# A change to a kernel

A Trainium2 kernel in raw Bass. Each change is traced through the code before it is run; then its result is given, and at the end why.

## The inputs

From the reference program:

~~~python
D_MODEL = 1024
BATCH = 1
SEQ = 256
DEPTH = 2
HEAD_DIM = 64
N_MEM = 256
MEM_HEADS = 4
CROSS_WIDTH = MEM_HEADS * HEAD_DIM
MIX_WIDTH = 12 * HEAD_DIM
ATTN_WIDTH = MIX_WIDTH + CROSS_WIDTH
EPS = 1e-6
NEG = -1e30
MLA_HEADS = 12
MLA_Q_RANK = 384
MLA_KV_RANK = 256
MLA_NOPE = 64
MLA_ROPE = 32
MLA_V = 64
MLA_QK = MLA_NOPE + MLA_ROPE
ROPE_THETA = 10000.0
Q_BLOCK = 128
MLA_IN = MLA_Q_RANK + MLA_KV_RANK + MLA_ROPE + CROSS_WIDTH
SWA_Q_HEADS = 12
SWA_KV_HEADS = 4
SWA_GROUP = SWA_Q_HEADS // SWA_KV_HEADS
WINDOW = 128
SWA_IN = (SWA_Q_HEADS + 2 * SWA_KV_HEADS) * HEAD_DIM + CROSS_WIDTH
D_FF = 4 * D_MODEL
N_MLA_LAYERS = (DEPTH + 1) // 2
N_SWA_LAYERS = DEPTH // 2
CHUNK = 64
CONV_WIDTH = D_MODEL // 2
LRU_WIDTH = D_MODEL // 2
CONV_GROUPS = CONV_WIDTH // HEAD_DIM
LRU_HEADS = LRU_WIDTH // HEAD_DIM
SHORT_CONV_K = 3
LRU_CONV_K = 4
RG_C = 8.0
SB_HEADS = D_MODEL // HEAD_DIM
D_FF_2 = ((8 * D_MODEL // 3 + 255) // 256) * 256
N_MOD = 6
def setup_inputs(seed=0):
    out = dict(first_inputs(seed))
    for name, value in second_inputs(seed + 1).items():
        if name != "x":
            out[name + "_2"] = value
    return out
def setup_inputs(seed=0):
    import zlib
    import numpy as np
    out = dict(_drawn_inputs(seed))
    spreads = {}
    factors = {'attn_norm_g': 6.198,
     'mem_norm_g': 8.0,
     'mla_q_norm_g': 8.0,
     'mla_kv_norm_g': 8.0,
     'swa_sinks': 14.894,
     'l0_mix_norm_2': 4.887,
     'l0_conv_b_b_2': 45.053,
     'l0_rg_a_b_2': 64.0,
     'l0_rg_x_b_2': 64.0,
     'l0_ffn_norm_2': 26.592,
     'l1_mix_norm_2': 149.292,
     'l1_q_norm_2': 200.0,
     'l1_k_norm_2': 200.0,
     'l1_ffn_norm_2': 37.253}
    for name, (base, spread) in spreads.items():
        noise = np.random.default_rng([zlib.crc32(name.encode()), seed]).standard_normal(out[name].shape)
        drawn = base * np.exp(spread * noise) if base else spread * noise
        out[name] = __import__('jax').numpy.asarray(drawn.astype(out[name].dtype))
    for name, factor in factors.items():
        out[name] = (out[name] * factor).astype(out[name].dtype)
    return out
~~~

## The kernel

This version passes the check below. Parts that the changes do not touch are left out, as marked.

~~~python
from contextlib import ExitStack
import math
import concourse.bass as bass
from concourse import mybir
F32 = mybir.dt.float32
F32R = mybir.dt.float32r
I32 = mybir.dt.int32
ALU = mybir.AluOpType
ACT = mybir.ActivationFunctionType
AX = mybir.AxisListType
P = 128
T = 256
NT = T // P
D = 1024
KD = D // P
# ... lines 16 to 19 left out
MLA_HEADS, QR, KVR, ROPE = 12, 384, 256, 32
# ... lines 21 to 25 left out
FF = 4 * D
GB = 256
SLOT = KD * BANK
# ... lines 29 to 41 left out
SHAPES = {"w_uq": (3, MLA_HEADS * QK), "w_ukv": (2, MLA_HEADS * 2 * HD), "swa": (KD, 384),
          "ffn_down0": (11, 256), "ffn_down1": (11, 256)}
SHAPE = [SHAPES.get(name, (KD, BANK)) for name, slots, _, _ in STREAM for _ in range(slots)]
SHAPE[FIRST_SLOT["w_in"] + 1] = (KD, QR + KVR + ROPE + CROSS - BANK)
# ... lines 46 to 52 left out
NORMS = [("mem", KD), ("attn0", KD), ("qn", 3), ("kvn", 2), ("mlp0", KD), ("attn1", KD), ("mlp1", KD),
         ("final", KD), ("mix0", KD), ("ffn0", KD), ("mix1", KD), ("ffn1", KD)]
MODULATED = {"mix0": (0, 0), "ffn0": (0, 1), "mix1": (1, 0), "ffn1": (1, 1)}
NORM_AT = {name: k for k, (name, _) in enumerate(NORMS)}
def squares(c):
    return 4 if c == KD else 1
def pieces(c):
    if c == KD:
        return [[0], [1], [2, 3], [4, 5], [6, 7]]
    return [list(range(a, min(a + 2, c))) for a in range(0, c, 2)]
NORM_SQ = [sum(squares(c) for name, c in NORMS[:k] if name != "mix0") for k in range(len(NORMS) + 1)]
SPLIT_NORMS = [c if name != "final" else 0 for name, c in NORMS]
NORM_PIECES = [sum(len(pieces(c)) for c in SPLIT_NORMS[:k]) for k in range(len(NORMS) + 1)]
ADA_GROUP = {"w_o0": 0, "up0": 1, "down0": 5, "swa": 9, "w_o1": 10, "up1": 11, "down1": 15, "gate_up0": 19}
HIDDEN_BEFORE = {"0": 0, "1": 16, "ffn0": 32, "ffn1": 43}
HEADS = [("mla", 0, h) for h in range(MLA_HEADS)] + [("cross", 0, h) for h in range(MEM_HEADS)] \
# ... lines 69 to 74 stand in the diff
    return hc % (MLA_HEADS + MEM_HEADS) % 3
def build(nc, a, out):
    ctx = ExitStack()
    with ctx:
        def sb(name, shape, dt=F32):
            return ctx.enter_context(nc.sbuf_tensor(name, shape, dt))
        def sem(name):
            return ctx.enter_context(nc.semaphore(name))
        raw = sb("raw", [P, 2, SLOT])
        w_hi = sb("w_hi", [P, 2, SLOT], F32R)
        w_lo = sb("w_lo", [P, 2, SLOT], F32R)
        ada_raw = sb("ada_raw", [P, 2, 2, BANK])
        xT = sb("xT", [P, KD, T])
        h_hi = sb("h_hi", [P, KD, T], F32R)
        gained_sq = nc.alloc_sbuf_tensor_at("gained_sq", [P, KD, T], F32, offset=nc.sbuf_base - 4 * KD * T)
        h_lo = sb("h_lo", [P, KD, T], F32R)
        h_full = nc.alloc_sbuf_tensor_at("h_full", [P, KD, T], F32, offset=nc.sbuf_base - 4 * KD * T)
# ... lines 92 to 99 left out
        modg = sb("modg", [P, 2, 2, KD])
# ... lines 101 to 110 left out
        silu_c = sb("silu_c", [P, KD])
# ... lines 112 to 116 left out
        def at(name, first, shape, dt=F32):
            return nc.alloc_sbuf_tensor_at(name, shape, dt, offset=arena_at + 4 * first)
        rows_mem = at("rows_mem", 3648, [P, NT, D])
        rows_x = at("rows_x", 5952, [P, NT, D])
        memT = at("memT", 8256, [P, KD, T])
        sq = at("sq", 10304, [P, KD, T])
# ... lines 123 to 139 left out
        sq_c = at("sq_c", 9792, [P, 3, T])
        cq_hi = at("cq_hi", 10560, [P, 3, T], F32R)
        cq_lo = at("cq_lo", 11328, [P, 3, T], F32R)
        ckv_hi = at("ckv_hi", 12096, [P, 2, T], F32R)
        ckv_lo = at("ckv_lo", 12608, [P, 2, T], F32R)
        cqT = at("cqT", 13120, [P, 3, T])
        ckvT = at("ckvT", 13888, [P, 2, T])
        rope_tmp = at("rope_tmp", 9792, [P, 4, NT, MLA_HEADS, HALF])
        inv_freq = at("inv_freq", 15936, [P, HALF])
        angle = at("angle", 15952, [P, 5, NT * HALF])
        o_rows0 = at("o_rows0", 5952, [P, NT, D])
# ... lines 151 to 156 stand in the diff
        qx1 = at("qx1", 2560, [P, 2, T])
        probs1 = at("probs1", 3072, [P, 3, BANK])
        probsT1 = at("probsT1", 8192, [P, 3, BANK])
        dist = at("dist", 4608, [P, 3 * P])
        alibi = at("alibi", 4992, [P, 2, 384])
        swa_kT_swapped = at("swa_kT_swapped", 12352, [P, 2, T])
        o_rows1 = at("o_rows1", 5760, [P, NT, D])
        conv_in = at("conv_in", 1024, [P, 4, T + 4])
# ... lines 165 to 177 left out
        sb_qT = at("sb_qT", 6144, [P, KD, T])
        sb_kT = at("sb_kT", 8192, [P, KD, T])
# ... lines 180 to 186 left out
        ps = ctx.enter_context(nc.psum_tensor("ps", [P, 8, BANK], F32))
        NORM_BANK, ADA_BANK = 6, 7
        GAINED_BANK = 5
        SCORE_BANKS, TURNED_BANKS = (2, 3, 0), (4, 5, 1)
        vec_loaded, mem_loaded, x_loaded, pos_loaded = sem("vec_loaded"), sem("mem_loaded"), sem("x_loaded"), sem("pos_loaded")
        rg_loaded = sem("rg_loaded")
        raw_loaded = [sem("raw_loaded0"), sem("raw_loaded1")]
        split_hi, split_lo = sem("split_hi"), sem("split_lo")
# ... lines 195 to 200 stand in the diff
        vec_cols, resid_ready = sem("vec_cols"), sem("resid_ready")
        norm_sq, norm_sum, norm_total = sem("norm_sq"), sem("norm_sum"), sem("norm_total")
        gained = sem("gained")
        norm_var, norm_y, norm_h, norm_hi, norm_lo = (sem("norm_var"), sem("norm_y"), sem("norm_h"),
                                                      sem("norm_hi"), sem("norm_lo"))
        lam_log, decay_rates, gqk_ready, dist_ready = sem("lam_log"), sem("decay_rates"), sem("gqk_ready"), sem("dist_ready")
        angles, sines, rope_done = sem("angles"), sem("sines"), sem("rope_done")
        scores, biased, exped, probs_turned, probs_copied, heads_done, o_copied = (
            sem("scores"), sem("biased"), sem("exped"), sem("probs_turned"), sem("probs_copied"),
            sem("heads_done"), sem("o_copied"))
        alibi_ready, sink_arg, sink_exp = sem("alibi_ready"), sem("sink_arg"), sem("sink_exp")
        mix_turned, mix_full, mix_hi, mix_lo = sem("mix_turned"), sem("mix_full"), sem("mix_hi"), sem("mix_lo")
        hid_sq, hid_hi, hid_lo = sem("hid_sq"), sem("hid_hi"), sem("hid_lo")
        xr_ready, gates, gates_out, decay, tanh_done, gain_sq, gain = (
            sem("xr_ready"), sem("gates"), sem("gates_out"), sem("decay"), sem("tanh_done"), sem("gain_sq"), sem("gain"))
        qk_sq, qk_var, qk_y, qk_scaled, qk_turned, qk_out = (
            sem("qk_sq"), sem("qk_var"), sem("qk_y"), sem("qk_scaled"), sem("qk_turned"), sem("qk_out"))
        z_ready, z_soft, sp_ready, sp_masked, u_ready, sums_ready, logw_ready, w_exped, w_masked = (
            sem("z_ready"), sem("z_soft"), sem("sp_ready"), sem("sp_masked"), sem("u_ready"), sem("sums_ready"),
            sem("logw_ready"), sem("w_exped"), sem("w_masked"))
        q_out, k_out, qk_banks = sem("q_out"), sem("k_out"), sem("qk_banks")
        out_copied, stored = [sem("out_copied0"), sem("out_copied1")], sem("stored")
# ... lines 223 to 228 left out
        def ring(buf, slot, kc, cols):
            return buf[:, slot, 0:kc * cols].rearrange("p (c n) -> p c n", c=kc)
        class Slot:
            def __init__(self, phase, j, i=None, step=0):
                n = FIRST_SLOT[phase] + j
                grow = (lambda per, first: first) if i is None else (lambda per, first: i * (step * per) + first)
                self.slot = n % 2
                self.first = n < 2
                self.kc, self.cols = SHAPE[n]
                self.words = self.kc * self.cols
# ... lines 239 to 243 left out
        def turn(phase, j, i=None, step=0):
            return FIRST_TURN[phase] + j if i is None else i * step + (FIRST_TURN[phase] + j)
# ... lines 246 to 258 left out
        for key, name in (("rga_b", "l0_rg_a_b_2"), ("rgx_b", "l0_rg_x_b_2")):
            load_rows(rows_a, a[name].rearrange("(c two) j -> c (two j)", two=2), COL_A[key])
# ... lines 261 to 264 left out
        for key, name in (("gq", "l1_q_norm_2"), ("gk", "l1_k_norm_2")):
            for half in range(2):
                vector_loads.append((rows_b[COL_B[key]:COL_B[key] + 1, half * HD:(half + 1) * HD],
                                     a[name].rearrange("(o d) -> o d", o=1)))
        @block.sync
        def _(sp):
            def load(s, src):
                if not s.first:
                    sp.wait_ge(split_lo, s.free)
                kc = s.kc
                to, cut = ring(raw, s.slot, kc, s.cols), kc // 2
                sp.dma_start(to[:, 0:cut, :], src[:, 0:cut, :]).then_inc(raw_loaded[s.slot], 16)
                sp.dma_start(to[:, cut:kc, :], src[:, cut:kc, :]).then_inc(raw_loaded[s.slot], 16)
# ... lines 278 to 291 left out
            def load_columns(phase, w, slots, order=None):
                for j in range(slots):
                    at_block = order[j] if order else j
                    load(Slot(phase, j), k_major(w)[:, :, at_block * BANK:(at_block + 1) * BANK])
            def load_mlp(l):
# ... lines 297 to 300 left out
                with sp.Fori(0, 2) as i:
                    for j in range(4):
                        load(Slot(f"down{l}", j, i, 4), w_down[:, j * KD:(j + 1) * KD, bass.ds(i * BANK, BANK)])
            def load_ffn(l):
                gate, up, down = (k_major(a[f"l{l}_ffn_w_{x}_2"]) for x in ("gate", "up", "down"))
                def load_pair(s, first):
                    both = ring(raw, s.slot, KD, 2 * GB)
                    sp.wait_ge(split_lo, s.free)
                    sp.dma_start(both[:, :, 0:GB], gate[:, :, bass.ds(first, GB)]).then_inc(raw_loaded[s.slot], 16)
                    sp.dma_start(both[:, :, GB:2 * GB], up[:, :, bass.ds(first, GB)]).then_inc(raw_loaded[s.slot], 16)
# ... lines 311 to 314 left out
                with sp.Fori(0, 4) as i:
                    for j in range(2):
                        load(Slot(f"ffn_down{l}", j, i, 2), down[:, j * 11:(j + 1) * 11, bass.ds(i * 256, 256)])
            load_columns("w_o0", a["w_o"][0], 2)
# ... lines 319 to 321 left out
            load_columns("w_o1", a["w_o"][1], 2)
# ... lines 323 to 335 left out
        def _(pool):
# ... lines 337 to 349 left out
            for f in range(HALF):
                last = nc.gpsimd.memset(inv_freq[:, f:f + 1], float(10000.0 ** (-(f * 2.0) / ROPE)))
            last.then_inc(consts, 1)
            ada = [k_major(a[f"l{l}_ada_w_2"]) for l in range(2)]
            def ada_load(l, slot, group, quarter, m):
                if not (isinstance(m, int) and m < 2):
                    pool.wait_ge(ada_step, m * 2 - 2)
                pool.dma_start(ada_raw[:, slot, :, :], ada[l][:, 2 * quarter:2 * quarter + 2, group])\
                    .then_inc(ada_loaded[slot], 16)
            def ada_loads(first, last):
                cut = 12 * (first // 12)
                with pool.Fori(first, last) as g:
# ... lines 362 to 364 left out
            def ada_pair(group, half):
                for u in range(2):
                    at_group = slice(group % 12 * BANK, (group % 12 + 1) * BANK)
                    ada_load(group // 12, u, at_group, 2 * half + u, 4 * group + 2 * half + u)
# ... lines 369 to 383 left out
            pool.wait_ge(parts_done, parts_through(FIRST_SLOT["lru_in"] - 1))
            step(nc.gpsimd.memset(rg_w[:, :, :, :], 0.0), 8)
            for g, w in enumerate((a["l0_rg_a_w_2"], a["l0_rg_x_w_2"])):
                for half in range(2):
                    pool.dma_start(rg_w[half * HD:(half + 1) * HD, g, :, half * HD:(half + 1) * HD],
                                   w.rearrange("(b two) i j -> two i b j", two=2)[half]).then_inc(rg_loaded, 16)
            ada_loads(19, 23)
            ada_pair(23, 1)
            pool.wait_ge(parts_done, parts_through(FIRST_SLOT["qkv"] - 1))
# ... lines 393 to 399 left out
            mask = strict[:, :].unsqueeze(1).to_broadcast([P, 2, P])
# ... lines 401 to 415 left out
        def wait_pair(eng, name, q):
# ... lines 417 to 420 left out
            elif name == "mix1":
                for b in range(2):
                    eng.wait_ge(acc_out[b], turn("ffn_down0", q) + 1)
            elif name in ("qn", "kvn"):
                wait_source(eng, name)
            else:
                phase = {"mlp0": "w_o0", "attn1": "down0", "mlp1": "w_o1", "final": "down1", "ffn0": "lru_out",
                         "ffn1": "sb_out"}[name]
                eng.wait_ge(acc_out[q % 2], turn(phase, q // 2) + 1)
        def wait_source(eng, name):
# ... lines 431 to 434 left out
            else:
                last = {"qn": turn("w_in", 0), "kvn": turn("w_in", 1), "mlp0": turn("w_o0", 1), "attn1": turn("down0", 1),
                        "mlp1": turn("w_o1", 1), "final": turn("down1", 1), "ffn0": turn("lru_out", 1),
                        "mix1": turn("ffn_down0", 3), "ffn1": turn("sb_out", 1), "out": turn("ffn_down1", 3)}[name]
                eng.wait_ge(acc_out[0], last + 1)
                eng.wait_ge(acc_out[1], last + 1)
# ... lines 441 to 449 left out
        def _(act):
            steps = [0]
            def link(ins):
                steps[0] += 1
                ins.then_inc(act_step, 1)
                act.wait_ge(act_step, steps[0])
            def split(s, halves=(0, 1)):
                act.wait_ge(raw_loaded[s.slot], s.loaded)
                if not s.first:
                    act.wait_ge(parts_done, s.used)
                for half in halves:
                    cut = slice(half * s.words // 2, (half + 1) * s.words // 2)
                    nc.scalar.activation(w_hi[:, s.slot, cut], raw[:, s.slot, cut], ACT.Copy).then_inc(split_hi, 1)
            def norm(name, used=None, before_parts=None, meanwhile=None):
# ... lines 464 to 485 left out
                if used is not None:
                    before_parts()
                    act.wait_ge(parts_done, used)
# ... lines 489 to 499 left out
            def acc(b, cols=BANK):
                return ps[:, b, 0:cols]
            def wait_part(s, b):
                act.wait_ge(parts_done, wait_count(s, b))
# ... lines 504 to 525 left out
            nc.scalar.activation(silu_c[:, :], col_a[:, COL_A["c"]:COL_A["c"] + KD], ACT.Silu).then_inc(sines, 1)
# ... lines 527 to 535 left out
            for g in range(3):
                act.wait_ge(parts_done, Slot("w_uq", 0).before + 2 * g + 1)
# ... lines 538 to 541 left out
            for g in range(3):
                act.wait_ge(parts_done, Slot("w_ukv", 0).before + 2 * g + 1)
# ... lines 544 to 579 left out
            def heads(first, last):
                for hc in range(first, last + 1):
                    if hc < last:
# ... lines 583 to 596 left out
            def mlp(l):
                norm(f"mlp{l}")
                split(Slot(f"up{l}", 1))
                for j in range(8):
                    s = Slot(f"up{l}", j)
                    for b in range(2):
# ... lines 603 to 606 left out
                        act.wait_ge(acc_out[b], turn(f"up{l}", j) + 1)
                        nc.scalar.activation(full, full, ACT.Square).then_inc(hid_sq, 1)
                        act.wait_ge(hid_sq, 16 * l + 2 * j + b + 1)
                        nc.scalar.activation(a_hi[:, at_pair, :], full, ACT.Copy).then_inc(hid_hi, 1)
                    split(Slot(f"up{l}", j + 2))
                for j in range(7):
                    split(Slot(f"down{l}", j + 2))
# ... lines 614 to 616 left out
            for j in range(4):
                wait_part(Slot("swa", j), 0)
                two = acc(0).rearrange("p (c t) -> p c t", c=2)
                if j < 2:
                    nc.scalar.activation(swa_qT[:, 3 * j:3 * j + 2, :], two, ACT.Copy, scale=-HD ** -0.5).then_inc(acc_out[0], 1)
                elif j == 2:
                    nc.scalar.activation(swa_kT_swapped[0:HD, :, :], two[HD:P], ACT.Copy)
                    nc.scalar.activation(swa_kT_swapped[HD:P, :, :], two[0:HD], ACT.Copy)
                    nc.scalar.activation(swa_kT[:, :, :], two, ACT.Copy).then_inc(acc_out[0], 1)
                else:
                    nc.scalar.activation(qx1[:, :, :], two, ACT.Copy, scale=-HD ** -0.5).then_inc(acc_out[0], 1)
# ... lines 628 to 664 left out
            act.wait_ge(parts_done, parts_through(FIRST_SLOT["lru_in"] + 4))
            for n, q in enumerate(LRU_PAIRS):
                if q < 2:
                    act.wait_ge(acc_out[q], turn("lru_in", 4) + 1)
# ... lines 669 to 674 left out
            def ffn(l):
# ... lines 676 to 678 left out
                for j in range(11):
# ... lines 680 to 682 left out
                    act.wait_ge(acc_out[1], turn(f"gate_up{l}", j) + 1)
                    nc.scalar.activation(a_hi[:, at_pair, :], a_full[:, at_pair, :], ACT.Copy).then_inc(hid_hi, 1)
# ... lines 685 to 694 left out
            def qk_rows(j):
                part, half = j // 2, j % 2
                for b in range(2):
# ... lines 698 to 701 left out
                    nc.scalar.activation(sb_rows[:, part, b, half * BANK:(half + 1) * BANK], acc(b), ACT.Copy).then_inc(acc_out[b], 1)
                    if part < 2:
                        if j >= 1:
                            act.wait_ge(qk_var, j)
                        act.wait_ge(acc_out[b], turn("qkv", j) + 1)
                        nc.scalar.activation(sb_sq[:, b, :], sb_rows[:, part, b, half * BANK:(half + 1) * BANK], ACT.Square).then_inc(qk_sq, 1)
# ... lines 708 to 750 left out
        def _(dve):
            steps = [0]
            def link(ins):
                steps[0] += 1
                ins.then_inc(dve_step, 1)
                dve.wait_ge(dve_step, steps[0])
            def split(s, halves=(0, 1)):
                for half in halves:
                    cut = slice(half * s.words // 2, (half + 1) * s.words // 2)
                    dve.wait_ge(split_hi, s.split + (half + 1))
                    nc.vector.tensor_tensor(w_lo[:, s.slot, cut], raw[:, s.slot, cut], w_hi[:, s.slot, cut].bitcast(F32),
# ... lines 762 to 771 left out
            def norm(name, used=None, summed=False, before_low=None, meanwhile=None):
# ... lines 773 to 776 left out
                if c == KD:
# ... lines 778 to 791 left out
                if name in gains:
                    cols, key, first = gains[name]
                    gain_of = lambda ch: cols[:, COL_A[key] + first + ch:COL_A[key] + first + ch + 1]
# ... lines 795 to 808 left out
                for q, chunks in enumerate(pieces(c)):
# ... lines 810 to 812 left out
                    if used is not None and q == 1:
                        before_low()
                        dve.wait_ge(parts_done, used)
# ... lines 816 to 822 left out
            def final_and_mix0():
# ... lines 824 to 845 left out
                def low(q):
                    dve.wait_ge(norm_hi, NORM_PIECES[k2] + q + 1)
                    for ch in pieces(KD)[q]:
# ... lines 849 to 854 left out
                for q, chunks in enumerate(pieces(KD)):
# ... lines 856 to 863 left out
                low(len(pieces(KD)) - 1)
            def wait_part(s, b):
                dve.wait_ge(parts_done, wait_count(s, b))
            def two(bank):
                return ps[:, bank, :].rearrange("p (c t) -> p c t", c=2)
            def sum_before(following, j, b):
                if (j, b) == (1, 0) and following:
                    sum_squares(following)
            def add_to_residual(phase, j, following=None):
                for b in range(2):
# ... lines 874 to 880 stand in the diff
                    wait_part(Slot(phase, j), b)
                    for ch in range(2):
                        x = xT[:, 4 * j + 2 * b + ch, :]
                        g = 16 + 4 * j + 2 * b + ch
                        ins = nc.vector.scalar_tensor_tensor(x, ps[:, b, ch * T:(ch + 1) * T], mod[:, l, g:g + 1], x,
                                                             ALU.mult, ALU.add)
                    ins.then_inc(acc_out[b], 1)
                    sum_before(following, j, b)
            for q in range(4):
                dve.wait_ge(turned, 1 + q)
                nc.vector.tensor_copy(memT[:, 2 * q:2 * q + 2, :], two(2 + q)).then_inc(unturned, 1)
# ... lines 892 to 921 left out
            def mem_values(l, values):
                wait_part(Slot("mem", l), 1)
                nc.vector.tensor_copy(values[:, :, :], two(1)).then_inc(acc_out[1], 1)
# ... lines 925 to 941 left out
            for g in range(3):
                dve.wait_ge(parts_done, Slot("w_uq", 0).before + 2 * g + 2)
# ... lines 944 to 947 left out
            def rope(src, to, heads):
                c, sn = (x[:, :, :].unsqueeze(2).to_broadcast([P, NT, heads, HALF]) for x in (cosT, sinT))
# ... lines 950 to 956 left out
            for g in range(3):
                dve.wait_ge(parts_done, Slot("w_ukv", 0).before + 2 * g + 2)
# ... lines 959 to 961 left out
                if g == 0:
                    dve.wait_ge(sines, 3)
                    dve.wait_ge(acc_out[1], turn("w_uq", 2) + 1)
                    rope(krow[:, :, :].unsqueeze(2), krot[:, :, :].unsqueeze(2), 1)
                    dve.wait_ge(acc_out[0], turn("w_uq", 2) + 1)
                    rope(q_rows[:, :, :, HD:QK], q_rows[:, :, :, HD:QK], MLA_HEADS)
            nc.vector.tensor_copy(k_rows[:, :, :, HD:QK],
                                  krot[:, :, :].unsqueeze(2).to_broadcast([P, NT, MLA_HEADS, ROPE])).then_inc(rope_done, 1)
# ... lines 970 to 973 left out
            def bias_head(hc):
                kind, l, h = HEADS[hc]
                g, j, bank = hc // 4, hc % 4, SCORE_BANKS[lane(hc)]
# ... lines 977 to 979 left out
                if kind == "cross":
                    nc.vector.tensor_reduce(negmax[:, g, :, j], two(bank), AX.X, ALU.min).then_inc(biased, 1)
# ... lines 982 to 987 left out
                for t, cut in enumerate((slice(0, P), slice(P, 3 * P))):
                    ins = nc.vector.tensor_tensor_reduce(p[:, cut], ps[:, bank, cut], bias[:, cut], 1.0, start, ALU.add,
                                                         ALU.min, negmax[:, g, t, j:j + 1])
                ins.then_inc(biased, 1)
            def group_out(g, rows_to, first):
# ... lines 993 to 998 left out
                nc.vector.tensor_tensor(rows_to[:, :, first:first + 4 * HD].rearrange("p t (h d) -> p t h d", h=4),
                                        ps[:, 6 + g % 2, :].rearrange("p (t h d) -> p t h d", t=NT, h=4),
                                        rsum[:, :, :].unsqueeze(3).to_broadcast([P, NT, 4, HD]), ALU.mult).then_inc(o_copied, 1)
                dve.wait_ge(o_copied, g + 1)
            def heads(first, last, rows_to, begun=0):
                for hc in range(first, last + 2):
                    if hc < last:
# ... lines 1006 to 1009 left out
                        if hc % 4 == 3 and HEADS[hc][0] == "swa":
# ... lines 1011 to 1013 left out
                            nc.vector.tensor_tensor(sinkexp[:, :, :], negmax[:, g, :, :],
                                                    sink[:, h:h + 4].unsqueeze(1).to_broadcast([P, NT, 4]), ALU.add)\
# ... lines 1016 to 1024 left out
            def ada_unit(m, slot, quarter, loads):
                dve.wait_ge(ada_loaded[slot], loads)
                for q in range(2):
                    w, c = ada_raw[:, slot, q, :], silu_c[:, 2 * quarter + q:2 * quarter + q + 1]
# ... lines 1029 to 1034 left out
            def ada_units(phase, j, i=None):
                slot_no = 2 * ADA_GROUP[phase] + j
# ... lines 1037 to 1043 left out
            def ada_keep(first, last):
                ada_group_done(last)
                link(nc.vector.tensor_copy(ada_cols[:, 4 * first:4 * last], ps[:, ADA_BANK, 4 * first:4 * last]))
            def modulation(l):
                c = COL_B[f"ada_b{l}"]
                link(nc.vector.tensor_tensor(mod[:, l, :], ada_cols[:, 48 * l:48 * (l + 1)], col_b[:, c:c + 48], ALU.add))
                for q, key in enumerate((f"mix{l}", f"ffn{l}")):
                    ins = nc.vector.scalar_tensor_tensor(modg[:, l, q, :], mod[:, l, 8 + 24 * q:16 + 24 * q], 1.0,
                                                         col_a[:, COL_A[key]:COL_A[key] + KD], ALU.add, ALU.mult)
                link(ins)
            heads(0, 16, o_rows0)
            mix_low(0, [two(2 + q) for q in range(4)])
# ... lines 1056 to 1061 left out
            def mlp(l):
                ada_group_done(ADA_GROUP[f"w_o{l}"] + 1)
                norm(f"mlp{l}", summed=True)
                split(Slot(f"up{l}", 1))
                def hidden(i):
                    grow = (lambda per, first: first) if i is None else (lambda per, first: i * per + first)
                    for j in range(2):
                        for b in range(2):
                            at_pair = slice(4 * j + 2 * b, 4 * j + 2 * b + 2) if i is None else bass.ds(i * 8 + (4 * j + 2 * b), 2)
                            dve.wait_ge(hid_hi, grow(4, HIDDEN_BEFORE[str(l)] + 2 * j + b + 1))
                            nc.vector.tensor_tensor(a_lo[:, at_pair, :], a_full[:, at_pair, :],
                                                    a_hi[:, at_pair, :].bitcast(F32), ALU.subtract).then_inc(hid_lo, 1)
# ... lines 1074 to 1079 left out
                for j in range(8):
                    ada_units(f"down{l}", j)
                    if j % 4 == 3:
                        add_to_residual(f"down{l}", j // 4, following=("attn1", "final")[l])
                    if j < 7:
                        split(Slot(f"down{l}", j + 2))
                ada_group_done(ADA_GROUP[f"down{l}"] + 4)
# ... lines 1087 to 1109 left out
            mix_low(1, [two(2 + q) for q in range(4)])
# ... lines 1111 to 1121 left out
            def conv(to, src, taps, cols, key, bias=None, signal=None):
                for k in range(taps):
                    for c in range(4):
                        w = cols[:, key + 4 * k + c:key + 4 * k + c + 1]
# ... lines 1126 to 1135 left out
            for b in range(2):
                dve.wait_ge(acc_out[b], turn("lru_in", 0) + 1)
# ... lines 1138 to 1141 left out
            for b in range(2):
                wait_part(Slot("lru_in", 2), b)
                cut = slice(2 * b, 2 * b + 2)
                dve.wait_ge(acc_out[b], turn("lru_in", 1) + 1)
                nc.vector.tensor_tensor(conv_in[:, cut, 2:2 + T], gate_c[:, cut, :], two(b), ALU.mult).then_inc(acc_out[b], 1)
                dve.wait_ge(acc_out[b], turn("lru_in", 2) + 1)
# ... lines 1148 to 1161 left out
            dve.wait_ge(acc_out[0], turn("lru_in", 3) + 1)
            dve.wait_ge(acc_out[1], turn("lru_in", 3) + 1)
# ... lines 1164 to 1167 left out
            for q in range(2):
                wait_part(Slot("lru_in", 4), q)
                cut = slice(2 * q, 2 * q + 2)
                nc.vector.tensor_tensor(y_mix[:, cut, :], y_mix[:, cut, :], two(q), ALU.mult).then_inc(acc_out[q], 1)
# ... lines 1172 to 1176 left out
            def ffn(l):
                norm(f"ffn{l}", summed=True)
                split(Slot(f"gate_up{l}", 1))
                def hidden(j, i=None):
# ... lines 1181 to 1186 left out
                    dve.wait_ge(parts_done, s.before + 2)
                    dve.wait_ge(acc_out[0], grow(turn(f"gate_up{l}", j) + 1))
                    nc.vector.tensor_tensor(full, full, two(1), ALU.mult).then_inc(acc_out[1], 1)
                    dve.wait_ge(hid_hi, grow(HIDDEN_BEFORE[f"ffn{l}"] + j + 1))
                    nc.vector.tensor_tensor(a_lo[:, at_pair, :], full, a_hi[:, at_pair, :].bitcast(F32),
                                            ALU.subtract).then_inc(hid_lo, 1)
                    split(ahead)
                def add(i):
                    for b in range(2):
                        dve.wait_ge(parts_done, i * 4 + (Slot(f"ffn_down{l}", 1).before + b + 1))
                        if isinstance(i, int):
# ... lines 1198 to 1205 stand in the diff
                for j in (8, 9, 10):
                    hidden(j)
                if l == 0:
                    ada_keep(19, 24)
                    modulation(1)
                with dve.Fori(0, 3) as i:
                    split(Slot(f"ffn_down{l}", 2, i, 2))
# ... lines 1213 to 1221 left out
            for j in range(6):
                if j < 4:
                    part, half = j // 2, j % 2
# ... lines 1225 to 1235 left out
                    for b in range(2):
                        x = sb_rows[:, part, b, half * BANK:(half + 1) * BANK].rearrange("p (h d) -> p h d", h=8)
                        ins = nc.vector.tensor_tensor(x, x, sb_ms[:, 3, b, :].unsqueeze(2).to_broadcast([P, 8, HD]), ALU.mult)
# ... lines 1239 to 1259 left out
            mix_low(3, [two(2 + q) for q in range(4)])
# ... lines 1261 to 1269 left out
        def _(pe):
            def product(to, sh, sl, mh, ml, first, last):
                nc.tensor.matmul(to, sh, mh, start=first, stop=False, skip_group_check=True)
                nc.tensor.matmul(to, sh, ml, start=False, stop=False, skip_group_check=True)
                return nc.tensor.matmul(to, sl, mh, start=False, stop=last, skip_group_check=True)
            def features(s, b, blocks, hi, lo, first=True, last=True, chunk=0):
                wh, wl = ring(w_hi, s.slot, s.kc, s.cols), ring(w_lo, s.slot, s.kc, s.cols)
                for q, block_of in enumerate(blocks):
                    for c in range(s.kc):
# ... lines 1279 to 1284 stand in the diff
                cut = slice(t * P, (t + 1) * P)
                for c in range(s.kc):
                    ins = product(to, hi[:, c, cut], lo[:, c, cut], wh[:, c, col:col + n], wl[:, c, col:col + n],
                                  first and c == 0, last and c == s.kc - 1)
                return ins
            def at_col(col):
                return lambda w, c: w[:, c, col:col + P]
            def wait_acc(b, t):
                pe.wait_ge(acc_out[b], t)
            def norm_sum_all(name):
                k = NORM_AT[name]
                pe.wait_ge(norm_sum, k + 1)
                wide = NORMS[k][1] == KD
                ins = nc.tensor.matmul(ps[:, NORM_BANK, 0:T], ones[:, :], scratch[:, 0, :], start=True, stop=not wide)
                if wide:
                    pe.wait_ge(norm_sq, NORM_SQ[k + 1])
                    for ch in (KD - 2, KD - 1):
                        ins = nc.tensor.matmul(ps[:, NORM_BANK, 0:T], ones[:, :], norm_io(name)[1][:, ch, :], start=False,
                                               stop=ch == KD - 1)
# ... lines 1304 to 1306 left out
            def ada_reduce(group):
                pe.wait_ge(ada_step, group * 8 + 8)
                for q in range(4):
                    col = group * 4 + q
                    to = ps[:, ADA_BANK, col:col + 1] if isinstance(group, int) else ps[:, ADA_BANK, bass.ds(col, 1)]
# ... lines 1312 to 1314 left out
            def two_bank_slot(phase, j, i=None, step=0, reduce=None):
                s = Slot(phase, j, i, step)
                pe.wait_ge(split_lo, s.split + 2)
                for b in range(2):
                    if b and reduce is not None:
                        ada_reduce(reduce)
                    wait_acc(b, turn(phase, j, i, step))
                    features(s, b, [at_col((2 * b + q) * P) for q in range(2)], h_hi, h_lo).then_inc(parts_done, 1)
            def four_blocks(phase, slots, first=0):
                for j in range(first, slots):
                    two_bank_slot(phase, j)
            def as_chunks_arrive(phase, name, work=None, order=range(4)):
                s = Slot(phase, 0)
                wh, wl = ring(w_hi, s.slot, s.kc, s.cols), ring(w_lo, s.slot, s.kc, s.cols)
                if isinstance(name, int):
                    low_part, before, arriving = mix_lo, 4 * name, [[2 * q, 2 * q + 1] for q in order]
                else:
                    low_part, before, arriving = norm_lo, NORM_PIECES[NORM_AT[name]], pieces(KD)
                if work is None:
                    work = [("features", (2 * b * P, (2 * b + 1) * P)) for b in range(2)]
                regions = []
                for b, (kind, *what) in enumerate(work):
                    if kind == "features":
                        regions.append([(ps[:, b, q * T:(q + 1) * T],
                                         lambda c, col=col: (wh[:, c, col:col + P], wl[:, c, col:col + P], h_hi[:, c, :], h_lo[:, c, :]))
                                        for q, col in enumerate(what[0])])
                    else:
                        col, n, tiles = what
                        regions.append([(ps[:, b, to:to + n],
                                         lambda c, t=t: (h_hi[:, c, t * P:(t + 1) * P], h_lo[:, c, t * P:(t + 1) * P],
                                                         wh[:, c, col:col + n], wl[:, c, col:col + n]))
                                        for t, to in tiles])
                pe.wait_ge(split_lo, s.split + 2)
                for b in range(2):
                    if turn(phase, 0):
                        wait_acc(b, turn(phase, 0))
                for p, chunks in enumerate(arriving):
                    pe.wait_ge(low_part, before + p + 1)
                    for b in range(2):
# ... lines 1354 to 1357 left out
                        if chunks is arriving[-1]:
                            ins.then_inc(parts_done, 1)
            def turn_pair(bank, src, ncols=P):
                for ch in range(2):
                    for t in range(NT):
                        ins = nc.tensor.transpose(ps[0:ncols, bank, ch * T + t * P:ch * T + (t + 1) * P], src(ch, t), ident[:, :])
# ... lines 1364 to 1376 left out
            as_chunks_arrive("mem", "mem", [("features", (0, P)), ("rows", CROSS, CROSS, [(0, 0), (1, T)])])
# ... lines 1378 to 1380 left out
            features(s, 0, [at_col(0), at_col(P)], h_hi, h_lo).then_inc(parts_done, 1)
            norm_sum_all("attn0")
            wait_acc(1, 1)
            token_rows(s, ps[:, 1, 0:T], 0, CROSS, CROSS, h_hi, h_lo, last=False)
            token_rows(s, ps[:, 1, T:2 * T], 1, CROSS, CROSS, h_hi, h_lo, first=False).then_inc(parts_done, 1)
            as_chunks_arrive("w_in", "attn0")
            s, t = Slot("w_in", 1), turn("w_in", 1)
            pe.wait_ge(split_lo, s.split + 2)
            wait_acc(0, t)
            features(s, 0, [at_col(0), at_col(P + ROPE)], h_hi, h_lo).then_inc(parts_done, 1)
            norm_sum_all("qn")
            wait_acc(1, t)
            features(s, 1, [at_col(2 * P + ROPE)], h_hi, h_lo, last=False)
            for tile in range(NT):
                ins = token_rows(s, ps[:, 1, T + tile * ROPE:T + (tile + 1) * ROPE], tile, P, ROPE, h_hi, h_lo,
                                 first=False, last=tile == 1)
            ins.then_inc(parts_done, 1)
            norm_sum_all("kvn")
            for phase, name, hi, lo, n in (("w_uq", "qn", cq_hi, cq_lo, 4 * QK), ("w_ukv", "kvn", ckv_hi, ckv_lo, 8 * HD)):
                s = Slot(phase, 0)
                wait_norm(name)
                pe.wait_ge(split_lo, s.split + 2)
                for g in range(3):
                    for tile in range(NT):
                        wait_acc(tile, turn(phase, g))
                        token_rows(s, ps[:, tile, 0:n], tile, g * n, n, hi, lo).then_inc(parts_done, 1)
            pe.wait_ge(rope_done, 1)
            pe.wait_ge(resid_ready, 4)
            for c in range(2):
                pe.wait_ge(acc_out[c], turn("w_ukv", 2) + 1)
# ... lines 1411 to 1417 left out
            def score_head(hc):
# ... lines 1419 to 1422 left out
                if kind == "cross":
                    rows_of = slice(h % 2 * HD, (h % 2 + 1) * HD)
                    q, k = (qx0 if l == 0 else qx1)[rows_of, h // 2, :], (mem_k0 if l == 0 else mem_k1)[rows_of, h // 2, :]
                    nc.tensor.matmul(s[:, 0:T], q[:, 0:P], k, start=True, stop=False, skip_group_check=True)
                    nc.tensor.matmul(s[:, T:2 * T], q[:, P:T], k, start=False, stop=True, skip_group_check=True).then_inc(scores, 1)
# ... lines 1428 to 1435 left out
                nc.tensor.matmul(s[:, 0:P], q[:, 0:P], k[:, 0:P], start=True, stop=False, skip_group_check=True)
                nc.tensor.matmul(s[:, P:3 * P], q[:, P:T], k, start=False, stop=True, skip_group_check=True).then_inc(scores, 1)
# ... lines 1438 to 1448 left out
            def values_head(hc):
# ... lines 1450 to 1456 left out
                for n, (qt, kt) in enumerate(blocks):
# ... lines 1458 to 1463 left out
                    ins = nc.tensor.matmul(ps[:, 6 + g % 2, qt * T + j * HD:qt * T + (j + 1) * HD], p[:, n * P:(n + 1) * P], v,
                                           start=j == 0 and n == 0, stop=j == 3 and n == len(blocks) - 1, skip_group_check=True)
                ins.then_inc(heads_done, 1)
            def heads(first, last, begun=0, values_ready=None):
                for hc in range(first + begun, first + 2):
                    score_head(hc)
                for hc in range(first, last + 1):
                    if hc + 2 < last:
# ... lines 1472 to 1474 left out
                    if hc < last:
# ... lines 1476 to 1489 left out
            def mlp(l):
                norm_sum_all(f"mlp{l}")
                as_chunks_arrive(f"up{l}", f"mlp{l}")
                two_bank_slot(f"up{l}", 1)
                with pe.Fori(1, 4) as i:
                    two_bank_slot(f"up{l}", 0, i, 2, reduce=i + (ADA_GROUP[f"up{l}"] - 1))
                    two_bank_slot(f"up{l}", 1, i, 2)
                for i in range(2):
                    for j in range(4):
                        s = Slot(f"down{l}", 4 * i + j)
# ... lines 1500 to 1511 stand in the diff
            as_chunks_arrive("swa", "attn1", [("features", (0, P)), ("features", (2 * P,))])
            for j in range(1, 4):
                s, t = Slot("swa", j), turn("swa", j)
                pe.wait_ge(split_lo, s.split + 2)
                wait_acc(0, t)
                blocks = [at_col(0), at_col(P)] if j < 3 else [at_col(P), at_col(2 * P)]
                features(s, 0, blocks, h_hi, h_lo).then_inc(parts_done, 1)
# ... lines 1519 to 1525 left out
                if j < 2:
                    features(s, 1, [at_col(2 * P)], h_hi, h_lo).then_inc(parts_done, 1)
                else:
                    col = 2 * P if j == 2 else 0
                    token_rows(s, ps[:, 1, 0:P], 0, col, P, h_hi, h_lo, last=False)
                    token_rows(s, ps[:, 1, P:2 * P], 1, col, P, h_hi, h_lo, first=False).then_inc(parts_done, 1)
            pe.wait_ge(kept_columns, 1)
            pe.wait_ge(acc_out[0], turn("swa", 3) + 1)
            heads(16, 32, begun=2, values_ready=turn("swa", 3) + 1)
# ... lines 1535 to 1542 left out
            for ch in (0, KD - 2, KD - 1):
                ins = nc.tensor.matmul(ps[:, GAINED_BANK, 0:T], ones[:, :], gained_sq[:, ch, :], start=ch == 0, stop=ch == KD - 1)
# ... lines 1545 to 1549 left out
            for g in range(2):
                for c in range(4):
                    ins = nc.tensor.matmul(ps[:, 2 + 2 * g + c // 2, c % 2 * T:(c % 2 + 1) * T], rg_w[:, g, c, :], xr[:, c, :],
                                           start=c % 2 == 0, stop=c % 2 == 1, skip_group_check=True)
# ... lines 1554 to 1558 left out
            def ffn(l):
# ... lines 1560 to 1563 left out
                    two_bank_slot(f"gate_up{l}", 0, i, 2, reduce=i + 18 if l == 0 else None)
                    two_bank_slot(f"gate_up{l}", 1, i, 2)
                two_bank_slot(f"gate_up{l}", 10, reduce=23 if l == 0 else None)
                def down(i):
                    for j in range(2):
                        s = Slot(f"ffn_down{l}", j, i, 2)
                        pe.wait_ge(hid_lo, HIDDEN_BEFORE[f"ffn{l}"] + (6 if j == 0 else 11))
                        pe.wait_ge(split_lo, s.split + 2)
# ... lines 1572 to 1578 stand in the diff
            norm_sum_all("mix1")
            def turn_qk(j):
                pe.wait_ge(qk_scaled, j + 1)
                for q in range(2):
                    if j >= 2:
                        pe.wait_ge(qk_out, 2 * (j - 2) + q + 1)
                    turn_pair(2 + 2 * (j % 2) + q, lambda ch, t: sb_rows[:, j // 2, t, (4 * (j % 2) + 2 * q + ch) * P:
                                                                         (4 * (j % 2) + 2 * q + ch + 1) * P]).then_inc(qk_turned, 1)
            def z_head(h):
# ... lines 1588 to 1591 left out
                nc.tensor.matmul(z[:, 0:T], sb_kT[rows_of, c, 0:P], sb_qT[rows_of, c, :], start=True, stop=False,
                                 skip_group_check=True)
                nc.tensor.matmul(z[:, T:T + P], sb_kT[rows_of, c, P:T], sb_qT[rows_of, c, P:T], start=False, stop=True,
                                 skip_group_check=True).then_inc(z_ready, 1)
            as_chunks_arrive("qkv", "mix1", [("rows", 0, BANK, [(b, 0)]) for b in range(2)])
            for j in range(1, 6):
                s, t = Slot("qkv", j), turn("qkv", j)
                pe.wait_ge(split_lo, s.split + 2)
                for b in range(2):
# ... lines 1601 to 1605 left out
                    token_rows(s, ps[:, b, :], b, 0, BANK, h_hi, h_lo).then_inc(parts_done, 1)
                if 1 <= j < 5:
                    turn_qk(j - 1)
            pe.wait_ge(acc_out[0], turn("qkv", 5) + 1)
            pe.wait_ge(pool_step, 12)
            def sum_head(h):
# ... lines 1612 to 1615 left out
                nc.tensor.matmul(to[:, 0:384], suffix[:, :], sp_of, start=True, stop=False, skip_group_check=True)
                nc.tensor.matmul(to[:, P:T], ones[:, :], sp_of[:, T:T + P], start=False, stop=True,
                                 skip_group_check=True).then_inc(sums_ready, 1)
            def sb_values(h):
# ... lines 1620 to 1623 left out
                for n, (qt, kt) in enumerate(((0, 0), (1, 0), (1, 1))):
                    ins = nc.tensor.matmul(ps[:, 6 + g % 2, qt * T + j * HD:qt * T + (j + 1) * HD],
                                           sb_u[:, h % 4, n * P:(n + 1) * P], sb_rows[:, 2, kt, h * HD:(h + 1) * HD],
                                           start=j == 0 and n == 0, stop=j == 3 and n == 2, skip_group_check=True)
                ins.then_inc(heads_done, 1)
            for h in range(SB_HEADS + 2):
                if h == 2:
                    pe.wait_ge(acc_out[1], turn("qkv", 5) + 1)
# ... lines 1632 to 1663 left out
~~~

## The check

Each version is built for the chip and then run in the instruction-level simulator with its race detector on. The run must end, and the outputs must be finite and agree with the reference within bounds. A version can fail by a data race, a semaphore race, a deadlock, NaN or inf, wrong values, a read of memory that it has not written, or a refusal by the build. The simulator fills memory that was never written with NaN and refuses most reads of bytes that still belong to an earlier tile.

## Change 1, to the kernel above

~~~diff
--- before.py
+++ after.py
@@ -69,6 +69,7 @@
     + [("swa", 1, h) for h in range(SWA_HEADS)] + [("cross", 1, h) for h in range(MEM_HEADS)]
 SPLIT_AFTER = (3, 6)
 SB_HEADS = 16
+DOWN_BANKS = ((0, 2), (4, 2))
 LRU_ORDER = (4, 1, 2, 3, 0)
 LRU_PAIRS = (2, 3, 0, 1)
 def lane(hc):
@@ -151,6 +152,7 @@
         a_hi = at("a_hi", 0, [P, FF // P, T], F32R)
         a_lo = at("a_lo", 8192, [P, FF // P, T], F32R)
         a_full = at("a_full", 8192, [P, FF // P, T])
+        a_both = at("a_both", 0, [P, 2, FF // P, T], F32R)
         swa_qT = at("swa_qT", 0, [P, 6, T])
         swa_kT = at("swa_kT", 1536, [P, 2, T])
         swa_v = at("swa_v", 2048, [P, NT, 4 * HD])
@@ -195,6 +197,7 @@
         parts_done = sem("parts_done")
         acc_out = [sem("acc_out0"), sem("acc_out1")]
         ada_loaded = [sem("ada_loaded0"), sem("ada_loaded1")]
+        half_added = sem("half_added")
         ada_step, ada_reduced, kept_columns = sem("ada_step"), sem("ada_reduced"), sem("kept_columns")
         consts, dve_step, act_step, pool_step = sem("consts"), sem("dve_step"), sem("act_step"), sem("pool_step")
         turned, unturned = sem("turned"), sem("unturned")
@@ -874,7 +877,12 @@
                     s = Slot(phase, j if phase.startswith("w_o") else 4 * j + 3)
                     wait_part(s, b)
                     x = xT[:, 4 * j + 2 * b:4 * j + 2 * b + 2, :]
-                    nc.vector.tensor_tensor(x, x, two(b), ALU.add).then_inc(acc_out[b], 1)
+                    if phase.startswith("w_o"):
+                        nc.vector.tensor_tensor(x, x, two(b), ALU.add).then_inc(acc_out[b], 1)
+                    else:
+                        first = DOWN_BANKS[j][b]
+                        link(nc.vector.tensor_tensor(x, x, ps[:, first:first + 2, 0:T], ALU.add))
+                        nc.vector.tensor_tensor(x, x, ps[:, first:first + 2, T:2 * T], ALU.add).then_inc(acc_out[b], 1)
                     sum_before(following, j, b)
             def add_gated(phase, j, l, following=None):
                 for b in range(2):
@@ -1198,8 +1206,14 @@
                             x, g = xT[:, 2 * i + b, :], mod[:, l, 40 + 2 * i + b:41 + 2 * i + b]
                         else:
                             x, g = xT[:, bass.ds(i * 2 + b, 1), :], mod[:, l, bass.ds(i * 2 + (40 + b), 1)]
-                        y = ps[:, b, 0:T] if isinstance(i, int) else ps[:, b, 0:T].unsqueeze(1)
-                        nc.vector.scalar_tensor_tensor(x, y, g, x, ALU.mult, ALU.add).then_inc(acc_out[b], 1)
+                        for half in range(2):
+                            y = ps[:, b, half * T:(half + 1) * T]
+                            y = y if isinstance(i, int) else y.unsqueeze(1)
+                            ins = nc.vector.scalar_tensor_tensor(x, y, g, x, ALU.mult, ALU.add)
+                            if half == 0:
+                                ins.then_inc(half_added, 1)
+                                dve.wait_ge(half_added, i * 2 + (8 * l + b + 1))
+                        ins.then_inc(acc_out[b], 1)
                 with dve.Fori(0, 4) as i:
                     for j in range(2):
                         hidden(j, i)
@@ -1279,6 +1293,14 @@
                         ins = product(ps[:, b, q * T:(q + 1) * T], block_of(wh, c), block_of(wl, c),
                                       hi[:, chunk + c, :], lo[:, chunk + c, :],
                                       first and q == 0 and c == 0, last and q == len(blocks) - 1 and c == s.kc - 1)
+                return ins
+            def block_beside(s, bank, block_of, first, last, chunk):
+                wh, wl = ring(w_hi, s.slot, s.kc, s.cols), ring(w_lo, s.slot, s.kc, s.cols)
+                for c in range(s.kc):
+                    nc.tensor.matmul(ps[:, bank, :].rearrange("p (two t) -> p two t", two=2), block_of(wh, c),
+                                     a_both[:, :, chunk + c, :], start=first and c == 0, stop=False, skip_group_check=True)
+                    ins = nc.tensor.matmul(ps[:, bank, 0:T], block_of(wl, c), a_hi[:, chunk + c, :], start=False,
+                                           stop=last and c == s.kc - 1, skip_group_check=True)
                 return ins
             def token_rows(s, to, t, col, n, hi, lo, first=True, last=True):
                 wh, wl = ring(w_hi, s.slot, s.kc, s.cols), ring(w_lo, s.slot, s.kc, s.cols)
@@ -1500,12 +1522,13 @@
                         pe.wait_ge(hid_lo, HIDDEN_BEFORE[str(l)] + 4 * (j + 1))
                         pe.wait_ge(split_lo, s.split + 2)
                         for b in range(2):
-                            if j == 0:
+                            if j == 0 and (i == 0 or b == 1):
                                 wait_acc(b, turn(f"down{l}", i))
                             if b == 1 and j % 2 == 0:
                                 ada_reduce(ADA_GROUP[f"down{l}"] + 2 * i + j // 2 - 1)
-                            features(s, b, [at_col((2 * b + q) * P) for q in range(2)], a_hi, a_lo, first=j == 0, last=j == 3,
-                                     chunk=KD * j).then_inc(parts_done, 1)
+                            for q in range(2):
+                                ins = block_beside(s, DOWN_BANKS[i][b] + q, at_col((2 * b + q) * P), j == 0, j == 3, KD * j)
+                            ins.then_inc(parts_done, 1)
                 ada_reduce(ADA_GROUP[f"down{l}"] + 3)
             mlp(0)
             norm_sum_all("attn1")
@@ -1572,7 +1595,7 @@
                         for b in range(2):
                             if j == 0:
                                 wait_acc(b, i + turn(f"ffn_down{l}", 0))
-                            features(s, b, [at_col(b * P)], a_hi, a_lo, first=j == 0, last=j == 1, chunk=11 * j).then_inc(parts_done, 1)
+                            block_beside(s, b, at_col(b * P), j == 0, j == 1, 11 * j).then_inc(parts_done, 1)
                 with pe.Fori(0, 4) as i:
                     down(i)
             ffn(0)
~~~

### Trace

1. The diff, in order.
- `DOWN_BANKS = ((0, 2), (4, 2))`: bank pairs for the two output halves of `down`.
- `a_both`: [P, 2, 32, T] F32R at arena word 0, over `a_hi` and `a_lo`.
- `half_added`: a new semaphore.
- `add_to_residual`: for `down`, two adds from `ps[:, first:first + 2, ...]`, with `link` between them.
- `add` in `ffn`: two accumulating instructions per bank, with `half_added` between them.
- `block_beside`: a 512-column matmul into a whole bank, then a 256-column one into its first half.
- `down` in PE `mlp`: two banks per `b`; the accumulator wait is dropped for i = 1, b = 0.
- `ffn_down` in PE: banks 0 and 1 through `block_beside`.

2. Does `a_both` name the right bytes? `a_hi` holds 32 x 256 = 8192 words from 0, and `a_lo` starts at 8192. Index 0 of dimension 1 is therefore `a_hi` and index 1 is `a_lo`. PE waits on `hid_lo` before reading them. ACT writes the high part, then DVE subtracts it from `a_full` and increments `hid_lo`, so both parts precede the read. For j = 3 of layer 0 the wait is 16, which is all 16 pairs of chunks.

3. Is `block_beside` legal and numerically right? The moving operand has 2 x 256 = 512 columns, and the output is 512 fp32 in one bank, which is the limit. The first half gets wh·hi + wl·hi and the second gets wh·lo. Their sum is the former three products. The first matmul has `start=True` and covers the full bank; every later one accumulates onto bits it set. Only one group lives in each bank, so no start clears another group's bits.

4. The `down` residual read: q = 0 and q = 1 go to banks first and first + 1. `ps[:, first:first + 2, 0:T]` has shape [P, 2, T], the shape of `x`. Each DVE instruction has one PSUM tensor input. The second add reads the `x` written by the first, and `link` waits for `dve_step` in between. `acc_out[b]` rises once, after the second read.

5. The `ffn` residual: do the `half_added` values fit? For l = 0, i = 0 they are 1 and 2; for i = 3 they are 7 and 8; for l = 1, i = 0 the first is 9. There are 2 increments per trip and 8 per layer. Each increment is awaited by the engine that issues it before the next one, so no wait can be met by another increment. PE waits for `acc_out[b]` before reusing bank b.

6. Second half of `down`, i = 1. For b = 0 the banks are 4 and 5, and i = 0 used 0 to 3, so there is no conflict with the adds of i = 0. For b = 1 banks 2 and 3 are reused, and `wait_acc(1, turn("down", 1))` requires the i = 0, b = 1 add to be finished. That closes the reuse of banks 2 and 3.

7. First half of `down`, i = 0, b = 0. The banks are now 0 and 1. Who used bank 1 last? `two_bank_slot` for slot 7 of `up` writes bank b for b = 0 and 1, so bank 1 holds hidden chunks 30 and 31 until they are copied out, which raises `acc_out[1]`. The new code waits `wait_acc(b, turn(...))` with b = 0, on `acc_out[0]` only. The wait for `acc_out[1]` comes with b = 1, after the b = 0 products have been issued. Before the change b = 0 touched only bank 0.

8. Does another wait order the evacuation of bank 1 before the write?
- `hid_lo` at j = 0 needs only `HIDDEN_BEFORE + 4`, the pieces from slots 0 and 1. Slot 7, b = 1 is piece 16.
- `split_lo` for `down` slot 0: ACT issues `split(Slot("up", j + 2))` after j = 6, and that is `down` slot 0. It precedes ACT's work on slot 7. DVE's calls in the `up` loop are partly left out, but its `down` loop begins at `j + 2` as ACT's does. Even a later DVE position would give no order with the copy out of bank 1 unless it followed piece 16.
- `acc_out[0]` at `turn("down", 0)` is met by slot 7's b = 0 copy. In ACT's loop that b = 0 trip, with `hid_sq` and `hid_hi`, precedes b = 1, so its increment says nothing about b = 1.
- `ada_reduce` stands under `b == 1`, after the b = 0 blocks.
No printed wait closes it.

9. The run by hand: PE ends slot 7, b = 1 and increments `parts_done`; the copy of bank 1 may now start. PE meets `acc_out[0]`, issues 16 matmuls into bank 0 and then `start=True` into bank 1. The reader may still be at work or not started. If it is late, hidden values are lost; if they overlap, it is a bank collision, which the Trainium skill's PSUM page describes as an error that the hardware does not arbitrate. The 16 bank-0 matmuls make the copy likely to win in time, but elapsed time is not an order.

10. Is the same hole present elsewhere? In `ffn_down`, b = 0 uses bank 0 only and b = 1 bank 1 only, each with its own wait. The next `swa` or final work takes banks 0 and 1 after i = 0's adds. ACT's printed `up` code runs in both layers, so step 8 holds in `mlp(1)` too.

11. Weighing: operands, shapes, sums and semaphore counts close. The fault is PE's write of bank 1 at i = 0, j = 0, b = 0, q = 1, unordered with the read of `up` slot 7's bank 1. It is missing on every schedule, so a race detector should report it even where the copy wins and values stay right. The left-out lines could only rescue it through a late DVE split. A data race is the forecast.

Verdict before the run: it fails with a data race (chance of passing: 7 in 100).

### Result

The version read memory that it had not written, or went out of bounds.

~~~text
RuntimeError: Attempt to read data for sbuf tensor a_both_86 (id: 74) accessed memory that's potentially conflicting with
  - a_hi_83 (line 119, 
~~~

## Trying a fix

The message, cut after "a_hi_83 (line 119,", says that a read through `a_both` (id 74) met bytes that still belong to `a_hi`. The change's line `a_both = at("a_both", 0, ...)` makes a third allocation over `a_hi` and `a_lo`. ACT writes `a_hi`, DVE writes `a_lo`, and nothing writes `a_both`; `block_beside` then reads `a_both[:, :, chunk + c, :]`. Step 2 matched addresses and order, but not ownership. Writers and reader need one allocation. Making `a_hi` and `a_lo` views of `a_both` serves both `down` and `ffn_down` and every left-out use, which patching single writers would not. Separately, step 7's unordered write of bank 1 remains: before b = 0 of i = 0, PE can wait on both `acc_out` semaphores.

~~~diff
--- before.py
+++ after.py
@@ -150,8 +150,7 @@
         angle = at("angle", 15952, [P, 5, NT * HALF])
         o_rows0 = at("o_rows0", 5952, [P, NT, D])
-        a_hi = at("a_hi", 0, [P, FF // P, T], F32R)
-        a_lo = at("a_lo", 8192, [P, FF // P, T], F32R)
         a_full = at("a_full", 8192, [P, FF // P, T])
         a_both = at("a_both", 0, [P, 2, FF // P, T], F32R)
+        a_hi, a_lo = a_both[:, 0, :, :], a_both[:, 1, :, :]
         swa_qT = at("swa_qT", 0, [P, 6, T])
         swa_kT = at("swa_kT", 1536, [P, 2, T])
@@ -1523,6 +1522,7 @@
                         pe.wait_ge(split_lo, s.split + 2)
                         for b in range(2):
-                            if j == 0 and (i == 0 or b == 1):
-                                wait_acc(b, turn(f"down{l}", i))
+                            if j == 0 and b == i:
+                                for n in range(i, 2):
+                                    wait_acc(n, turn(f"down{l}", i))
                             if b == 1 and j % 2 == 0:
                                 ada_reduce(ADA_GROUP[f"down{l}"] + 2 * i + j // 2 - 1)
~~~

Both parts are now written and read as `a_both`, at unchanged addresses. `a_full` keeps its own allocation, and each pair still passes to the low part by a write, as before. For i = 0 PE waits on both banks, and for i = 1 on `acc_out[1]` before banks 2 and 3; the counts are old ones, so no deadlock is expected. Risks are the slicing of a view with a register offset and a check that covers the whole span between the two parts. Chance of passing: 74 in 100.

The patched version passed the check.

The run confirms the two hunks together; neither was run alone, so the race hunk is not proven, and nothing was run on a chip. The race itself is read partly from left-out lines: the copies out of the `up` banks and DVE's `split` calls in the `up` loop are not printed. The view changes no address and no instruction order; it removes what the check refused and keeps the 512-column matmul. The waits order bank 1's copy before its write, at the price of one overlap: the bank 0 products of i = 0 now also wait for `acc_out[1]`. The printed code shows no other place to mend.

## Why change 1 failed

The rule that decides the case comes from the check as stated and the refused read: an overlapping tensor of another name does not inherit what was written. Before the change, `features` read through the writers' own names, `a_hi` and `a_lo`. By the layout the bytes were already written, with the `hid_lo` wait before the read, so this fault alone would not harm a chip (not run).

On a chip. Only the checker objects to this; by the code and the pages no harm to the result on a chip follows (not run).

The trace in hindsight. Step 2 stopped short, though what it says of addresses and order holds. It asked "Does `a_both` name the right bytes?" and took addresses and order as enough. It never asked under which name the bytes were written. The `at(...)` lines and the check's refusal of bytes that belong to an earlier tile showed it.

Step 11 therefore forecast the wrong fault, a data race. In `down`, the first `a_both` read, at b = 0, q = 0, comes before the first write to bank 1 at q = 1, so the race of steps 7 to 9 could not be met first. That race remains likely, though no run showed it; by the PSUM page a collision there would harm a chip. Step 11's claim that a race detector should report it was not shown by any run.

To carry over. When a change adds a second tensor over bytes that other tensors already cover, check for each read that the bytes were written through that same tensor or a view of it, as well as the addresses and the semaphore order.
